# A change to a kernel

A Trainium2 kernel in raw Bass. Each change is traced through the code before it is run; then its result is given, and at the end why.

## The inputs

From the reference program:

~~~python
D_MODEL = 1024
BATCH = 1
SEQ = 1024
DEPTH = 2
DEC_BATCH = 8
DEC_SEQ = 1
PAST_LEN = 8192
PAGE_SIZE = 128
N_EVEN = (DEPTH + 1) // 2
N_ODD = DEPTH // 2
POOL_WINDOWS = (2, 4, 8, 16)
N_POOL_GROUPS = len(POOL_WINDOWS)
D_POOL = D_MODEL
POOL_GROUP = D_POOL // N_POOL_GROUPS
POOL_BUF = max(POOL_WINDOWS) - 1
D_CONV = D_MODEL
CONV_K = 3
EVEN_IN = 2 * D_POOL + 4 * D_CONV
EVEN_MIX = D_POOL + D_CONV
SSM_EXPAND = 2
D_INNER = SSM_EXPAND * D_MODEL
SSM_HEAD_DIM = 64
SSM_HEADS = D_INNER // SSM_HEAD_DIM
SSM_GROUPS = 4
SSM_HEADS_PER_GROUP = SSM_HEADS // SSM_GROUPS
SSM_STATE = 128
SSM_CONV_K = 4
SSM_CONV_DIM = D_INNER + 2 * SSM_GROUPS * SSM_STATE
ODD_IN = D_INNER + SSM_CONV_DIM + SSM_HEADS
SSM_CHUNK = 128
N_MEM = 256
XA_HEADS = 4
XA_HEAD_DIM = D_MODEL // XA_HEADS
EPS = 1e-6
kernel_name = 'pool_conv_ssd_memxattn_decoder_step'
~~~

The reference program's inputs, by name, type and shape:

~~~text
x_prompt: float32 [1, 1024, 1024]
x_sample: float32 [8, 1, 1024]
mem_prompt: float32 [1, 256, 1024]
cache_mem_k: float32 [2, 8, 256, 4, 256]
cache_mem_v: float32 [2, 8, 256, 4, 256]
state_pool: float32 [1, 8, 15, 1024]
state_conv: float32 [1, 8, 2, 1024]
state_ssm_conv: float32 [1, 8, 3, 3072]
state_ssm: float32 [1, 8, 32, 64, 128]
norm_mix: float32 [2, 1024]
norm_xa: float32 [2, 1024]
norm_final: float32 [1024]
w_in_even: float32 [1, 1024, 6144]
pool_w: float32 [1, 4, 256, 256]
pool_scale: float32 [1, 1024]
conv_w: float32 [1, 3, 1024]
w_out_even: float32 [1, 2048, 1024]
w_in_odd: float32 [1, 1024, 5152]
ssm_conv_w: float32 [1, 4, 3072]
ssm_conv_b: float32 [1, 3072]
dt_bias: float32 [1, 32]
a_log: float32 [1, 32]
d_skip: float32 [1, 32]
ssm_norm: float32 [1, 2048]
w_out_odd: float32 [1, 2048, 1024]
w_xa_q: float32 [2, 1024, 1024]
w_xa_k: float32 [2, 1024, 1024]
w_xa_v: float32 [2, 1024, 1024]
w_xa_o: float32 [2, 1024, 1024]
~~~

## The kernel

This version passes the check below. Parts that the changes do not touch are left out, as marked.

~~~python
from contextlib import ExitStack, contextmanager
import numpy as np
import concourse.bass as bass
from concourse import mybir
F32 = mybir.dt.float32
F32R = mybir.dt.float32r
ALU = mybir.AluOpType
ACT = mybir.ActivationFunctionType
AX = mybir.AxisListType.X
ds = bass.ds
P = 128
D = 1024
KT = D // P
TP = 1024
NB = 8
T = TP + NB
NCH = 3
CH = T // NCH
TT = TP // P
NM = 256
MT = NM // P
HEADS, HD = 4, 256
# ... lines 23 to 47 left out
class Tally:
    def __init__(self):
        self.slot = [0, 0]
        self.result = 0
        self.taken = [0, 0]
        self.turn = 0
# ... lines 54 to 56 left out
        self.turn = 1 - s
# ... lines 58 to 60 left out
    def next(self, a):
        self.result += 1
        self.taken[a] += 1
        self.made[1 + a] += 1
        return a, self.result, self.taken[a]
    @contextmanager
    def loop(self, eng, lo, hi, units, results):
        was = [*self.slot], self.result, [*self.taken]
        with eng.Fori(lo, hi) as g:
            n = g - lo if lo else g
            self.slot = [v + n * (units // 2) for v in was[0]]
            self.result = was[1] + n * sum(results)
            self.taken = [v + n * r for v, r in zip(was[2], results)]
            self.made = [0, 0, 0]
            yield g
            assert self.made[0] in (0, units) and self.made[1:] in ([0, 0], [*results]), (self.made, units, results)
        n = hi - lo
        self.slot = [v + n * (units // 2) for v in was[0]]
        self.result = was[1] + n * sum(results)
        self.taken = [v + n * r for v, r in zip(was[2], results)]
def build(nc, ins, outs, scratch):
    ctx = ExitStack()
    with ctx:
        def sb(name, shape, dt=F32):
            return ctx.enter_context(nc.sbuf_tensor(name, shape, dt))
        def sem(name):
            return ctx.enter_context(nc.semaphore(name))
# ... lines 88 to 133 left out
        y_hi = a("y_hi", [P, 2, T], F32R)
        y_lo = a("y_lo", [P, 2, T], F32R)
# ... lines 136 to 153 left out
        q_hi = a("q_hi", [P, 2, T], F32R)
        q_lo = a("q_lo", [P, 2, T], F32R)
        kv_raw = a("kv_raw", [P, 2, 512])
        kv_hi = a("kv_hi", [P, 2, 512], F32R)
        kv_lo = a("kv_lo", [P, 2, 512], F32R)
        prob = a("prob", [P, 2, NM])
        pt_hi = a("pt_hi", [P, MT, 512], F32R)
        pt_lo = a("pt_lo", [P, MT, 512], F32R)
        cache = a("cache", [P, NB * MT, HD])
        q_bc = a("q_bc", [P, NB, HD])
        mx = a("mx", [P, 8])
        nmx = a("nmx", [P, 8])
        rsum = a("rsum", [P, 8])
# ... lines 167 to 173 stand in the diff
        dta = a("dta", [P, 9, G * E])
        acs_n = a("acs_n", [P, TT, G * E])
        acs_e = a("acs_e", [P, TT, G * E])
        dta_hi = a("dta_hi", [P, TT, G * E], F32R)
        dta_lo = a("dta_lo", [P, TT, G * E], F32R)
        dtb = a("dtb", [P, 16, NB])
# ... lines 180 to 233 left out
        acc = [ctx.enter_context(nc.psum_tensor(f"acc{i}", [P, NCH * 512], F32)) for i in range(2)]
        M0 = ctx.enter_context(nc.psum_tensor("M0", [P, 512], F32))
        M1 = ctx.enter_context(nc.psum_tensor("M1", [P, 512], F32))
        MS = [M0, M1]
        def a3(s):
            return acc[s][:, :].rearrange("p (n c) -> p n c", c=512)[:, :, 0:CH]
        def t3(ap):
            return ap.rearrange("p (n c) -> p n c", c=CH)
        ident_r, tri_r, mask_r = table[:, C_ID:C_ID + P], table[:, C_TRI:C_TRI + P], table[:, C_MASK:C_MASK + 512]
        ident, tri = ident_r.bitcast(F32), tri_r.bitcast(F32)
# ... lines 244 to 249 left out
        result = sem("result")
        moved = [sem("moved0"), sem("moved1")]
# ... lines 252 to 257 left out
        attended = sem("attended")
# ... lines 259 to 282 left out
        exped = sem("exped")
# ... lines 284 to 287 left out
        k_loaded = sem("k_loaded")
# ... lines 289 to 291 left out
        kv_split = sem("kv_split")
# ... lines 293 to 296 left out
        mix_done = sem("mix_done")
        mixed_out = sem("mixed_out")
        mm_ready = sem("mm_ready")
        mx_ready = sem("mx_ready")
# ... lines 301 to 303 left out
        prob_ready = sem("prob_ready")
        prob_turned = sem("prob_turned")
        pt_hi_ready = sem("pt_hi_ready")
        pt_ready = sem("pt_ready")
# ... lines 308 to 310 left out
        q_hi_ready = sem("q_hi_ready")
        qbc_done = sem("qbc_done")
        qbc_ready = sem("qbc_ready")
# ... lines 314 to 322 left out
        scored = sem("scored")
        smix_done = sem("smix_done")
# ... lines 325 to 328 left out
        spt_ready = sem("spt_ready")
# ... lines 330 to 332 left out
        ss_ready = sem("ss_ready")
# ... lines 334 to 340 left out
        sy_hi_ready = sem("sy_hi_ready")
# ... lines 342 to 348 left out
        v_loaded = sem("v_loaded")
# ... lines 350 to 354 left out
        xy_ready = sem("xy_ready")
        y_back = sem("y_back")
        y_hi_ready = sem("y_hi_ready")
        y_ready = sem("y_ready")
        y_ready2 = sem("y_ready2")
        y_stored = [sem("y_stored0"), sem("y_stored1")]
        y_turned = sem("y_turned")
        ydiag_done = sem("ydiag_done")
        yn_ready = sem("yn_ready")
        ynat_ready = sem("ynat_ready")
        yoff_done = sem("yoff_done")
# ... lines 366 to 371 stand in the diff
            t = Tally()
            def load(src, kb):
                s, n = t.unit()
                if not isinstance(n, int) or n > 1:
                    sp.wait_ge(w_split[s], n - 1)
                sp.dma_start(w_raw[:, s].rearrange("p (k n) -> p k n", k=kb), src).then_inc(w_loaded[s], 16)
            def columns(w, at):
                load(w.rearrange("(k p) n -> p k n", p=P)[:, :, ds(at, P)], KT)
            def out_rows(w, chunk, kb):
                wide = 1024 // kb
                for i in range(D // wide):
                    load(w.rearrange("(k p) n -> p k n", p=P)[:, ds(chunk * kb, kb), i * wide:(i + 1) * wide], kb)
            sp.dma_start(table_in[:, :], ins["constants"]).then_inc(tables, 16)
            row = 0
            for src, n in ((ins["norm_mix"].rearrange("l (j p) -> (l j) p", p=P), 16),
# ... lines 387 to 392 left out
                sp.dma_start(p_in[row:row + n, 0, :], src).then_inc(tables, 16)
                row += n
            sp.dma_start(p_in[0:96, 1, :], ins["ssm_conv_w"].rearrange("l k (j p) -> (l k j) p", p=P)).then_inc(tables, 16)
            for i in range(MT):
                sp.dma_start(x_in[:, i, :], ins["mem_prompt"][0, i * P:(i + 1) * P, :]).then_inc(x_loaded[i], 16)
            with sp.Fori(0, TT // 2) as m:
                for i in range(2):
                    sp.wait_ge(result, 2 * m + i + 2)
                    sp.dma_start(x_in[:, i, :], ins["x_prompt"][0].rearrange("(a p) d -> a p d", p=P)[ds(2 * m + i, 1)]
                                 .rearrange("a p d -> (a p) d")).then_inc(x_loaded[i], 16)
            sp.wait_ge(result, TT + 2)
            sp.dma_start(x_in[0:NB, 0, :], ins["x_sample"].rearrange("b s d -> (b s) d")).then_inc(x_loaded[0], 16)
            for l in range(2):
                for w in (ins["w_xa_k"], ins["w_xa_v"]):
                    if l == 0 and w is ins["w_xa_k"]:
                        columns(w[0], 0)
                        columns(w[0], P)
                        with t.loop(sp, 1, 4, 2, (1, 1)) as i:
                            for s in range(2):
                                columns(w[0], (2 * i + s) * P)
                    else:
                        with t.loop(sp, 0, 4, 2, (1, 1)) as i:
                            for s in range(2):
                                columns(w[l], (2 * i + s) * P)
            def cross(l):
# ... lines 418 to 427 stand in the diff
                columns(we, g * 256)
                columns(we, g * 256 + P)
                if first:
                    sp.wait_ge(sq_ready, 1)
                else:
                    sp.wait_ge(pw_split, g)
                sp.dma_start(pw_raw[:, :].rearrange("p (k n) -> p k n", k=2),
                             ins["pool_w"][0].rearrange("g (k p) n -> p (g k) n", p=P)[:, ds(2 * g, 2), :]).then_inc(pw_loaded, 16)
                if not first:
                    out_rows(wo, g - 1, 2)
                columns(we, D + g * 256)
# ... lines 439 to 453 left out
            wi, wo = ins["w_in_odd"][0], ins["w_out_odd"][0]
            st_in = ins["state_ssm"][0].rearrange("b h p n -> b (h p) n").rearrange("b (a p) n -> b p a n", p=P)
            st_to = outs["ssm_sample"][0].rearrange("b h p n -> b (h p) n").rearrange("b (a p) n -> b p a n", p=P)
            def state_load(g, q):
                for b in range(2):
                    sp.dma_start(st[:, q % 2, b], st_in[2 * q + b, :, ds(XT * g, XT), :]).then_inc(st_loaded[q % 2], 16)
            def state_store(g, q):
                sp.wait_ge(st_new, NB // 2 * g + q + 1)
                for b in range(2):
                    sp.dma_start(st_to[2 * q + b, :, ds(XT * g, XT), :], st[:, q % 2, b]).then_inc(st_stored[q % 2], 16)
            def ssm_units(g, last):
                for i in range(XT):
                    columns(wi, D_INNER + g * 512 + i * P)
                for q in range(2):
                    sp.wait_ge(st_stored[q], 64 * g + 1)
# ... lines 469 to 489 left out
            for i in range(TT + 1):
                rows = P if i < TT else NB
                sp.wait_ge(y_ready, i + 1)
                dst = outs["y_prompt"][0, i * P:(i + 1) * P, :] if i < TT else outs["y_sample"].rearrange("b s d -> (b s) d")
                sp.dma_start(dst, y_out[0:rows, i % 2, :]).then_inc(y_stored[i % 2], 16)
            for q in range(2):
                sp.wait_ge(y_stored[q], 16 * ((TT + 2 - q) // 2))
                sp.wait_ge(st_stored[q], 64 * G + 1)
        @block.gpsimd
        def _(pool):
            t = Tally()
            zcol = zero[:, 0:1]
            def split_to(raw_ap, hi, lo, width, done):
                pool.tensor_tensor(hi, raw_ap, zcol.to_broadcast([P, width]), ALU.add).then_inc(w_hi_done, 1)
                halves[0] += 1
                pool.wait_ge(w_hi_done, halves[0])
                pool.tensor_tensor(lo, raw_ap, hi.bitcast(F32), ALU.subtract).then_inc(done, 1)
            halves = [0]
            @contextmanager
            def loop(lo, hi, units, results, splits):
                was = halves[0]
                with t.loop(pool, lo, hi, units, results) as i:
                    halves[0] = was + (i - lo if lo else i) * splits
                    yield i
                halves[0] = was + (hi - lo) * splits
            def split(count=1):
                for _ in range(count):
                    s, n = t.unit()
                    pool.wait_ge(w_loaded[s], 16 * n)
                    pool.wait_ge(w_used[s], n)
                    split_to(w_raw[:, s, :], w_hi[:, s, :], w_lo[:, s, :], 1024, w_split[s])
            def cross(l):
                def memory(h):
                    pool.wait_ge(kv_loaded, 32 * (HEADS * l + h + 1))
                    pool.wait_ge(attended, HEADS * l + h + 1)
                    for i in range(2):
# ... lines 526 to 535 stand in the diff
            with loop(0, 16, 2, (1, 1), 0) as _:
                t.unit()
                t.unit()
            def pool_group(g, first):
                split(2)
# ... lines 541 to 543 left out
                split(2 if first else 4)
            pool_group(0, True)
            with loop(1, 4, 6, (7, 7), 7) as g:
# ... lines 547 to 552 left out
            def ssm_group(g, last):
                def sample(q):
# ... lines 555 to 569 left out
                    pool.tensor_tensor(st[:, b], st[:, b], bx[:, :], ALU.add).then_inc(st_new, 1)
# ... lines 571 to 583 left out
        def _(pe):
            t = Tally()
            ALL = ds(0, T)
            def three(w_h, w_l, m_h, m_l):
                return ((w_h, m_h), (w_h, m_l), (w_l, m_h))
            def take(extra=None):
                s, n = t.unit()
                pe.wait_ge(w_split[s], n)
                marks = [w_used[1 - s]] + ([extra] if extra is not None else [])
                return s, marks
            def begin(a):
                a, r, k = t.next(a)
                pe.wait_ge(moved[a], k)
                return a
# ... lines 598 to 600 left out
            def project(a, extra=None, wait_k=None):
                s, marks = take(extra)
                begin(a)
                project_part(a, s, marks, range(KT), wait_k)
            def project_part(a, s, marks, ks, wait_k=None):
                for k in ks:
                    if wait_k is not None:
                        pe.wait_ge(lo_ready, wait_k + k + 1)
                    w = slice(k * P, (k + 1) * P)
                    for j, (wt, mv) in enumerate(three(w_hi, w_lo, h_hi, h_lo)):
                        for n in range(NCH):
                            ins = pe.matmul(acc[a][:, n * 512:n * 512 + CH], wt[:, s, w], mv[:, k, n * CH:(n + 1) * CH],
                                            start=(k == 0 and j == 0), stop=(k == KT - 1 and j == 2))
                            if k == KT - 1 and j == 2 and n == NCH - 1:
                                ins.then_inc(result, 1)
                            else:
                                mark(ins, marks)
            def out_project(kb, hi, lo, first=None, sets=(0, 1)):
                wide = 1024 // kb
                if first is not None:
                    pe.wait_ge(*first)
                m = 0
                for i in range(D // wide):
                    s, marks = take()
                    for j in range(wide // P):
                        a = begin(sets[m % 2])
                        m += 1
                        for k in range(kb):
                            at = k * wide + j * P
                            for q, (wt, mv) in enumerate(three(w_hi, w_lo, hi, lo)):
                                for n in range(NCH):
                                    ins = pe.matmul(acc[a][:, n * 512:n * 512 + CH], wt[:, s, at:at + P],
                                                    mv[:, k, n * CH:(n + 1) * CH],
                                                    start=(k == 0 and q == 0), stop=(k == kb - 1 and q == 2))
                                    if k == kb - 1 and q == 2 and n == NCH - 1:
                                        ins.then_inc(result, 1)
                                    else:
                                        mark(ins, marks)
            def all_moved(a):
                pe.wait_ge(moved[a], t.taken[a] + 1)
# ... lines 641 to 687 left out
            def memory_tile(a):
                s, marks = take()
# ... lines 690 to 713 left out
            def pool_products(g):
                for i in range(2):
# ... lines 716 to 719 left out
                    for k in range(2):
                        at = k * 256 + i * P
# ... lines 722 to 726 left out
                    ins.then_inc(result, 1)
# ... lines 728 to 738 left out
            with t.loop(pe, 0, 4, 10, (8, 8)) as g:
                project(0)
                project(1)
                project(0)
                out_project(2, y_hi, y_lo, (y_ready2, 2 * g + 8), (1, 0))
                for a in (1, 0, 1, 0, 1):
                    project(a)
            out_project(2, y_hi, y_lo, (y_ready2, 16))
            def rows_out(parts):
                begin(1)
                for n, (src, width, lo) in enumerate(parts):
                    for i in range(KT):
# ... lines 751 to 791 stand in the diff
                        for k in range(2):
                            at = b * HD + k * P
                            for j, src in enumerate((q_hi, q_lo)):
                                ins = pe.matmul(MS[r % 2][:, at:at + P],
# ... lines 796 to 816 stand in the diff
                                    start=True, stop=True)
# ... lines 818 to 846 stand in the diff
            for i in range(3):
                state_rows(sc_rows, 24, 8 * i, i % 2)
            project_pair((1, 0), None, 2 * KT)
            s, marks = take()
            begin(1)
            project_part(1, s, marks, range(0, 4))
            pe.wait_ge(dt_padded, 1)
            for i in range(TT + 1):
                ins = pe.transpose(M0[:, i * 32:(i + 1) * 32], dt_rows[96:128, i * P:(i + 1) * P], ident[96:128, 96:128])
            ins.then_inc(dt_done, 1)
            project_part(1, s, marks, range(4, KT))
            pe.wait_ge(dta_ready, 1)
            pe.matmul(M1[:, 0:256], tri, dta[:, 0:TT, :].rearrange("p c h -> p (c h)"), start=True, stop=True).then_inc(acs_done, 1)
            for j, src in enumerate((dt_all, dta)):
                for i in range(16):
                    at = j * P + i * NB
# ... lines 863 to 868 left out
            def ssm_group(g, last):
# ... lines 870 to 916 left out
                def sample_spread(q):
                    pe.wait_ge(y_back, 8 * g + 2 * q + 2)
                    for j in range(2):
                        for b in range(2):
                            at = (2 * j + b) * P
                            ins = pe.matmul(M0[:, at:at + P], bc[:, j, TP + 2 * q + b:TP + 2 * q + b + 1].to_broadcast([P, P]),
                                            ident, start=True, stop=True)
# ... lines 924 to 926 left out
                for c in range(TT):
                    first_stage(c)
                    if c % 2 == 0:
                        s, marks = take()
# ... lines 931 to 972 left out
        def _(act):
            t = Tally()
            def copy(out, in_, done):
                return act.activation(out, in_, ACT.Copy).then_inc(done, 1)
# ... lines 977 to 1024 left out
            def root(where, dst, n):
                a, r, _ = where
# ... lines 1027 to 1042 left out
            def out_chunk():
                for m in range(KT):
                    t.next(m % 2)
# ... lines 1046 to 1054 left out
            def pool_group(g, first):
                for i in range(2):
                    a, r, _ = t.next(i)
# ... lines 1058 to 1066 left out
                for i in range(2):
                    a, r, _ = t.next(i)
# ... lines 1069 to 1077 left out
            def conv_pair(g):
                for i in range(2):
                    a, r, _ = t.next(0)
# ... lines 1081 to 1084 left out
                    a, r, _ = t.next(0)
                    act.wait_ge(result, r)
                    act.activation(t3(c_gate[:, i, :]), a3(a), ACT.Silu).then_inc(moved[a], 1)
# ... lines 1088 to 1098 left out
            def rows_from(parts):
                a, r, _ = t.next(1)
                act.wait_ge(result, r)
# ... lines 1102 to 1104 left out
                act.wait_ge(moved[a], t.taken[a] + 1)
# ... lines 1106 to 1111 left out
            def cross(l, n_th, waits, rows):
                norm(n_th, waits, before=rows)
                act.wait_ge(stored, 16 * (7 if l == 0 else 13))
                kt = scratch[l].rearrange("(a p) m -> p a m", p=P)
                vn = outs["mem_v"][l, 0].rearrange("(a p) h d -> p a h d", p=P)
                ck = ins["cache_mem_k"][l].rearrange("b (m p) h d -> p (b m) h d", p=P)
                cv_ = ins["cache_mem_v"][l].rearrange("b (m p) h d -> p (b m) h d", p=P)
                def load_memory(h):
                    act.dma_start(kv_raw[:, 0, :].rearrange("p (a m) -> p a m", a=2), kt[:, ds(2 * h, 2), :]).then_inc(kv_loaded, 16)
                    act.dma_start(kv_raw[:, 1, :].rearrange("p (a d) -> p a d", a=2),
# ... lines 1122 to 1134 stand in the diff
                        copy(q_bc[:, 2 * r:2 * r + 2, :], MS[r % 2][:, :].rearrange("p (b d) -> p b d", b=2), qbc_ready)
# ... lines 1136 to 1150 stand in the diff
                            if j >= 4:
# ... lines 1152 to 1188 stand in the diff
            act.dma_start(bias_bc[:, 0, :], ins["dt_bias"].partition_broadcast(P).rearrange("p a h -> p (a h)")).then_inc(dp_loaded, 16)
            act.dma_start(bias_bc[:, 1, :], ins["a_log"].partition_broadcast(P).rearrange("p a h -> p (a h)")).then_inc(dp_loaded, 16)
            act.dma_start(sc_rows[0:24, :], ins["state_ssm_conv"][0].rearrange("b t c -> (b t) c")).then_inc(sc_loaded, 16)
            act.dma_start(bias_bc[:, 2, :], ins["d_skip"].partition_broadcast(P).rearrange("p a h -> p (a h)")).then_inc(dp_loaded, 16)
            norm(3, waits)
            for i in range(3):
                t.next(i % 2)
            a, r, _ = t.next(1)
            act.wait_ge(result, r)
            copy(t3(dt_rows[96:128, 0:T]), a3(a)[96:128], moved[a])
            def conv_in(a, n):
                a, r, _ = t.next(a)
                act.wait_ge(result, r)
# ... lines 1202 to 1211 left out
            act.activation(bias_bc[:, 1, :], bias_bc[:, 1, :], ACT.Exp).then_inc(a_ready, 1)
# ... lines 1213 to 1215 left out
            act.activation(dte[:, :, :], dte[:, :, :], ACT.Exp, scale=-1.0).then_inc(dt_step, 1)
# ... lines 1217 to 1221 left out
            act.activation(acs_e[:, :, :], M1[:, 0:256].rearrange("p (c h) -> p c h", c=TT), ACT.Exp).then_inc(acs_e_ready, 1)
            act.wait_ge(dtb_done, 1)
            act.activation(dab[:, :, :], M0[:, P:2 * P].rearrange("p (a b) -> p a b", b=NB), ACT.Exp).then_inc(dab_ready, 1)
            conv_finish(bc[:, 0, :], 36, 1)
            conv_tile(1, bc[:, 1, :], 37, 2)
            def ssm_group(g, last):
# ... lines 1228 to 1244 left out
                for c in range(TT):
                    chunk(c)
                    if c % 2:
                        a, r, _ = t.next(0)
# ... lines 1249 to 1287 left out
            for i in range(TT + 1):
                a, r, _ = t.next(i % 2 ^ 1)
# ... lines 1290 to 1297 left out
        def _(dve):
            t = Tally()
            steps, made = [0], [0]
            def step(ins):
                ins.then_inc(dve_step, 1)
                steps[0] += 1
                made[0] += 1
                dve.wait_ge(dve_step, steps[0])
            @contextmanager
            def loop(lo, hi, units, results, per):
                was, made[0] = steps[0], 0
                with t.loop(dve, lo, hi, units, results) as i:
                    steps[0] = was + (i - lo if lo else i) * per
                    yield i
                    assert made[0] == per, made
                steps[0] = was + (hi - lo) * per
# ... lines 1314 to 1365 left out
            def norm(n_th, gain, adds=True, rows=None, rows_out=False):
# ... lines 1367 to 1387 left out
                split = n_th < 5
# ... lines 1389 to 1405 left out
            def add_chunk(sets=(0, 1)):
                for m in range(KT):
                    add_tile(m, sets[m % 2])
# ... lines 1409 to 1432 left out
            for g in range(4):
# ... lines 1434 to 1441 left out
                for i in range(2):
                    j = 2 * g + i
                    dve.wait_ge(moved[i], t.taken[i] + 1)
                    a, r, _ = t.next(i)
                    dve.wait_ge(result, r)
                    dve.scalar_tensor_tensor(out=t3(y32[:, :]), in0=a3(a), scalar=prm_col(PRM_PSC + j), in1=t3(gate[:, i, :]),
                                             op0=ALU.mult, op1=ALU.mult).then_inc(moved[a], 1)
                    dve.wait_ge(y_hi_ready, j + 1)
                    dve.tensor_tensor(y_lo[:, i, :], y32[:, :], y_hi[:, i, :].bitcast(F32), ALU.subtract).then_inc(y_ready2, 1)
                    dve.wait_ge(y_ready2, j + 1)
            step(dve.memset(cv[:, :, 0:2], 0.0))
            def conv_tile(i, j):
                t.next(0)
                a, r, _ = t.next(1)
                dve.wait_ge(moved[0], t.taken[0] + 1)
                dve.wait_ge(result, r)
                dve.tensor_tensor(t3(cv[:, i, 2:2 + T]), a3(a), t3(c_sb[:, :]), ALU.mult).then_inc(moved[a], 1)
                dve.wait_ge(moved[a], t.taken[a] + 1)
                taps = [prm_col(PRM_CW + 8 * k + j) for k in range(3)]
                state = st_conv[:, j, :].rearrange("p (b s) -> p b s", b=NB)
                dve.tensor_scalar(cc[:, 0:TP], cv[:, i, 0:TP], taps[0], None, ALU.mult).then_inc(cv_ready, 1)
# ... lines 1463 to 1472 left out
                if i == 0:
                    add_chunk((1, 0))
                a, r, _ = t.next(1)
                dve.wait_ge(result, r)
                dve.wait_ge(moved[0], gate_moved)
                dve.tensor_tensor(t3(cy32[:, i, :]), a3(a), t3(cc[:, :]), ALU.mult).then_inc(moved[a], 1)
                dve.wait_ge(moved[a], t.taken[a] + 1)
                dve.tensor_tensor(cy32[:, i, :], cy32[:, i, :], c_gate[:, i, :], ALU.mult).then_inc(cy32_ready, 1)
                dve.wait_ge(y_hi_ready, 8 + j + 1)
                dve.tensor_tensor(y_lo[:, i, :], cy32[:, i, :], y_hi[:, i, :].bitcast(F32), ALU.subtract).then_inc(y_ready2, 1)
            for g in range(4):
                for i in range(2):
# ... lines 1485 to 1508 stand in the diff
                            j = i - 1
                            dve.wait_ge(exped, 8 * n + j + 1)
# ... lines 1511 to 1534 stand in the diff
                    dve.tensor_scalar(s4[0:NB, 1:2], s4[0:NB, 0:1], -HD ** -0.5, None, ALU.mult).then_inc(snmx_ready, 1)
                    dve.wait_ge(s_exped, n + 1)
# ... lines 1537 to 1565 stand in the diff
                    take_rows(st_sc[:, 8 * i:8 * i + 8, :], NB * 3, i % 2)
            norm(3, PRM_MIX + KT, rows=conv_state)
            dve.memset(dt_rows[96:128, T:9 * P], 0.0).then_inc(dt_padded, 1)
            t.next(1)
            step(dve.memset(raw[:, 0:3], 0.0))
            sw = prm[:, PRM_SW:PRM_SW + 96].rearrange("p (k j) -> p k j", k=4)
            def gather(lo, n, taps, bias, state, src):
                step(dve.tensor_copy(g_prm[:, taps:taps + 4 * n].rearrange("p (k j) -> p k j", k=4), sw[:, :, ds(src, n)]))
                step(dve.tensor_copy(g_prm[:, bias:bias + n], prm[:, ds(PRM_SB + src, n)]))
                step(dve.tensor_copy(g_st[:, state:state + n, :], st_sc[:, ds(src, n), :]))
# ... lines 1576 to 1578 left out
            def taps_in(a, n, dst, taps, n_tiles, i, state, keep):
                dve.wait_ge(moved[a], n)
# ... lines 1581 to 1601 left out
            dve.tensor_tensor(dtx[:, :, :], M0[:, 0:9 * 32].rearrange("p (i h) -> p i h", h=32),
                              bias_bc[:, 0, :].unsqueeze(1).to_broadcast([P, 9, 32]), ALU.add).then_inc(dtx_ready, 1)
# ... lines 1604 to 1743 left out
    arrays, ins, outs = {}, {}, {}
# ... lines 1745 to 1747 left out
        ins[name] = nc.dram_tensor(f"in_{name}", a.shape, _mybir.dt.from_np(a.dtype), kind="ExternalInput").ap()
# ... lines 1749 to 1756 left out
~~~

## The check

Each version is built for the chip and then run in the instruction-level simulator with its race detector on. The run must end, and the outputs must be finite and agree with the reference within bounds. A version can fail by a data race, a semaphore race, a deadlock, NaN or inf, wrong values, a read of memory that it has not written, or a refusal by the build. The simulator fills memory that was never written with NaN and refuses most reads of bytes that still belong to an earlier tile.

## Change 1, to the kernel above

~~~diff
--- before.py
+++ after.py
@@ -167,7 +167,7 @@
         rinv = a("rinv", [P, 8])
         ss = a("ss", [P, MT, NB])
         sp = a("sp", [P, NM])
-        spt = a("spt", [P, MT, NB])
+        spt = a("spt", [P, MT, NB * NB])
         s4 = a("s4", [P, 4])
         a = Area(work)
         dt_all = a("dt_all", [P, 9, G * E])
@@ -366,6 +366,8 @@
         yz_ready = sem("yz_ready")
         zeroed = sem("zeroed")
         rows_copied = sem("rows_copied")
+        so_ready = sem("so_ready")
+        so_turned = sem("so_turned")
         block = ctx.enter_context(nc.Block())
         @block.sync
         def _(sp):
@@ -418,10 +420,10 @@
                 wq, wo = ins["w_xa_q"][l], ins["w_xa_o"][l]
                 columns(wq, 0)
                 columns(wq, P)
-                with t.loop(sp, 1, HEADS, 4, (5, 5)) as h:
-                    columns(wq, h * HD)
-                    columns(wq, h * HD + P)
-                    out_rows(wo, h - 1, 2)
+                with t.loop(sp, 0, HEADS - 1, 4, (6, 4)) as h:
+                    columns(wq, (h + 1) * HD)
+                    columns(wq, (h + 1) * HD + P)
+                    out_rows(wo, h, 2)
                 out_rows(wo, HEADS - 1, 2)
             we, wo = ins["w_in_even"][0], ins["w_out_even"][0]
             def pool_units(g, first):
@@ -526,10 +528,10 @@
                         split_to(kv_raw[:, i, :], kv_hi[:, i, :], kv_lo[:, i, :], 512, kv_split)
                 split(2)
                 memory(0)
-                with loop(1, HEADS, 4, (5, 5), 6) as h:
-                    split(2)
-                    memory(h)
-                    split(2)
+                with loop(0, HEADS - 1, 4, (6, 4), 6) as h:
+                    split(3)
+                    memory(h + 1)
+                    split()
                 split(2)
             pool.memset(zero[:, :], 0.0).then_inc(zeroed, 1)
             pool.wait_ge(zeroed, 1)
@@ -751,41 +753,22 @@
                         ins = pe.matmul(acc[1][32 * n:32 * n + width, i * P:(i + 1) * P], src[:, lo + i, :], ident,
                                         start=True, stop=True)
                 ins.then_inc(result, 1)
-            def attention(l, h):
+            def attention(l, h, last):
                 n = HEADS * l + h
-                pe.wait_ge(kv_split, 2 * n + 2)
-                all_moved(0)
-                all_moved(1)
-                score = [acc[0][:, 0:NM], acc[0][:, 512:512 + NM]]
                 turned = [acc[1][:, 0:NM], acc[1][:, 512:512 + NM]]
-                mixed = [acc[0][:, 1024:1536], acc[1][:, 1024:1536]]
-                def scores(i):
-                    if i >= 2:
-                        pe.wait_ge(exped, 8 * n + i - 1)
-                    for k in range(2):
-                        for j, (a, b) in enumerate(three(q_hi, q_lo, kv_hi, kv_lo)):
-                            ins = pe.matmul(score[i % 2], a[:, k, i * P:(i + 1) * P], b[:, 0, k * NM:(k + 1) * NM],
-                                            start=(k == 0 and j == 0), stop=(k == 1 and j == 2))
-                    ins.then_inc(scored, 1)
-                def turn(i):
-                    pe.wait_ge(prob_ready, 8 * n + i + 1)
-                    if i >= 2:
-                        pe.wait_ge(pt_ready, 8 * n + i - 1)
-                    for j in range(MT):
-                        ins = pe.transpose(turned[i % 2][:, j * P:(j + 1) * P], prob[:, i % 2, j * P:(j + 1) * P], ident)
-                    ins.then_inc(prob_turned, 1)
-                def mix(half):
-                    pe.wait_ge(pt_ready, 8 * n + 4 * half + 4)
-                    for k in range(2):
-                        if half:
-                            pe.wait_ge(mixed_out, 4 * n + k + 1)
-                        for m in range(MT):
-                            for j, (a, b) in enumerate(three(kv_hi, kv_lo, pt_hi, pt_lo)):
-                                at = m * HD + k * P
-                                ins = pe.matmul(mixed[k], a[:, 1, at:at + P], b[:, m, :],
-                                                start=(m == 0 and j == 0), stop=(m == 1 and j == 2))
-                        ins.then_inc(mix_done, 1)
-                for r in range(4):
+                mixed = acc[1][:, 1024:1536]
+                unit = [0]
+                def queries(i, ks, extra=None):
+                    if last:
+                        return
+                    marks = []
+                    if ks[0] == 0:
+                        unit[0], marks = take()
+                        begin(0)
+                    if extra is not None:
+                        marks = [extra]
+                    project_part(0, unit[0], marks, ks)
+                def spread(r):
                     if r >= 2:
                         pe.wait_ge(qbc_ready, 4 * n + r - 1)
                     for b in range(2):
@@ -796,21 +779,63 @@
                                                 src[:, k, TP + 2 * r + b:TP + 2 * r + b + 1].to_broadcast([P, P]), ident_r,
                                                 start=(j == 0), stop=(j == 1))
                     ins.then_inc(qbc_done, 1)
+                def scores(i):
+                    if i >= 2:
+                        pe.wait_ge(exped, 8 * n + i - 1)
+                    else:
+                        pe.wait_ge(qbc_ready, 4 * n + 3 + i)
+                    for k in range(2):
+                        for j, (a, b) in enumerate(three(q_hi, q_lo, kv_hi, kv_lo)):
+                            ins = pe.matmul(MS[i % 2][:, 0:NM], a[:, k, i * P:(i + 1) * P], b[:, 0, k * NM:(k + 1) * NM],
+                                            start=(k == 0 and j == 0), stop=(k == 1 and j == 2))
+                    ins.then_inc(scored, 1)
+                def turn(i):
+                    pe.wait_ge(prob_ready, 8 * n + i + 1)
+                    if i >= 2:
+                        pe.wait_ge(pt_ready, 8 * n + i - 1)
+                    for j in range(MT):
+                        ins = pe.transpose(turned[i % 2][:, j * P:(j + 1) * P], prob[:, i % 2, j * P:(j + 1) * P], ident)
+                    ins.then_inc(prob_turned, 1)
+                def mix(half, k):
+                    pe.wait_ge(pt_ready, 8 * n + 4 * half + 4)
+                    if half or k:
+                        pe.wait_ge(mixed_out, 4 * n + 2 * half + k)
+                    for m in range(MT):
+                        for j, (a, b) in enumerate(three(kv_hi, kv_lo, pt_hi, pt_lo)):
+                            at = m * HD + k * P
+                            ins = pe.matmul(mixed, a[:, 1, at:at + P], b[:, m, :],
+                                            start=(m == 0 and j == 0), stop=(m == 1 and j == 2))
+                    ins.then_inc(mix_done, 1)
+                pe.wait_ge(kv_split, 2 * n + 2)
+                all_moved(0)
+                all_moved(1)
+                spread(0)
+                spread(1)
+                queries(0, (0,))
+                spread(2)
+                spread(3)
                 for i in range(TT + 2):
                     if i < TT:
                         scores(i)
+                    if i == 6:
+                        mix(0, 0)
+                        queries(0, (7,))
+                        mix(0, 1)
                     if i >= 2:
                         turn(i - 2)
-                    if i == 5:
-                        mix(0)
-                mix(1)
-                pe.wait_ge(mixed_out, 4 * n + 4)
-            def sample_turn(n):
+                    if i < 6:
+                        queries(0, (i + 1,))
+                    elif i >= TT:
+                        queries(1, (2 * i - 16, 2 * i - 15))
+                mix(1, 0)
+                queries(1, (4,))
+                mix(1, 1)
+                queries(1, (5,), attended)
                 pe.wait_ge(ss_ready, n + 1)
                 for m in range(MT):
                     ins = pe.transpose(M0[0:NB, m * P:(m + 1) * P], ss[:, m, :], ident)
                 ins.then_inc(ss_turned, 1)
-            def sample_mix(n):
+                queries(1, (6,))
                 pe.wait_ge(sp_ready, n + 1)
                 for m in range(MT):
                     ins = pe.matmul(M1[:, m * NB:(m + 1) * NB], sp[0:NB, m * P:(m + 1) * P], ident[0:NB, 0:NB],
@@ -818,29 +843,26 @@
                 ins.then_inc(sp_turned, 1)
                 pe.wait_ge(spt_ready, n + 1)
                 pe.wait_ge(v_loaded, 16 * n + 16)
+                for b in range(NB):
+                    for m in range(MT):
+                        ins = pe.matmul(M0[0:NB, 0:HD], spt[:, m, b * NB:(b + 1) * NB], cache[:, b * MT + m, :],
+                                        start=(b == 0 and m == 0), stop=(b == NB - 1 and m == MT - 1))
+                ins.then_inc(smix_done, 1)
+                queries(1, (7,))
+                pe.wait_ge(so_ready, n + 1)
                 for k in range(2):
-                    for b in range(NB):
-                        for m in range(MT):
-                            ins = pe.matmul(M0[:, k * NB + b:k * NB + b + 1], cache[:, b * MT + m, k * P:(k + 1) * P],
-                                            spt[:, m, b:b + 1], start=(m == 0), stop=(m == 1))
-                ins.then_inc(smix_done, 1)
+                    ins = pe.matmul(M1[:, k * NB:(k + 1) * NB], sp[0:NB, k * P:(k + 1) * P], ident[0:NB, 0:NB],
+                                    start=True, stop=True)
+                ins.then_inc(so_turned, 1)
+                pe.wait_ge(mixed_out, 4 * n + 4)
+                out_project(2, y_hi, y_lo, (xy_ready, n + 1), (0, 1) if last else (1, 0))
             def cross(l, n_th, rows):
                 rows_out(rows)
                 norm(n_th)
                 project_pair((0, 1), attended, KT * (n_th - 1))
-                attention(l, 0)
-                with t.loop(pe, 1, HEADS, 4, (5, 5)) as h:
-                    n = HEADS * l + h - 1
-                    project(0, attended)
-                    sample_turn(n)
-                    project(1)
-                    sample_mix(n)
-                    out_project(2, y_hi, y_lo, (xy_ready, n + 1))
-                    attention(l, h)
-                n = HEADS * l + HEADS - 1
-                sample_turn(n)
-                sample_mix(n)
-                out_project(2, y_hi, y_lo, (xy_ready, n + 1))
+                with t.loop(pe, 0, HEADS - 1, 4, (6, 4)) as h:
+                    attention(l, h, False)
+                attention(l, HEADS - 1, True)
             cross(0, 2, ((u_keep, 23, 0), (c_keep, 10, 0)))
             norm(3)
             pe.wait_ge(sc_loaded, 16)
@@ -1122,13 +1144,11 @@
                                   vn[:, :, ds(h, 1), :].rearrange("p a h d -> p a (h d)")).then_inc(kv_loaded, 16)
                 def load_cache(src, h, done):
                     act.dma_start(cache[:, :, :], src[:, :, ds(h, 1), :].rearrange("p b h d -> p b (h d)")).then_inc(done, 16)
-                def queries(h, before):
-                    for i in range(2):
-                        a, r, _ = t.next(i)
-                        act.wait_ge(result, r)
-                        copy(t3(q_hi[:, i, :]), a3(a), q_hi_ready)
-                        before(i)
-                def attention(h):
+                def queries(i, a):
+                    a, r, _ = t.next(a)
+                    act.wait_ge(result, r)
+                    copy(t3(q_hi[:, i, :]), a3(a), q_hi_ready)
+                def attention(h, last):
                     n = HEADS * l + h
                     for r in range(4):
                         act.wait_ge(qbc_done, 4 * n + r + 1)
@@ -1136,15 +1156,19 @@
                     def mix_out(half):
                         for k in range(2):
                             act.wait_ge(mix_done, 4 * n + 2 * half + k + 1)
-                            copy(y_hi[:, k, half * 512:half * 512 + 512],
-                                 (acc[0] if k == 0 else acc[1])[:, 1024:1536], y_hi_ready)
+                            copy(y_hi[:, k, half * 512:half * 512 + 512], acc[1][:, 1024:1536], y_hi_ready)
                     for i in range(TT + 2):
                         if i < TT:
                             if i >= 2:
                                 act.wait_ge(prob_turned, 8 * n + i - 1)
                             act.wait_ge(nmx_ready, 8 * n + i + 1)
-                            act.activation(prob[:, i % 2, :], acc[0][:, (i % 2) * 512:(i % 2) * 512 + NM], ACT.Exp,
+                            act.activation(prob[:, i % 2, :], MS[i % 2][:, 0:NM], ACT.Exp,
                                            bias=nmx[:, i:i + 1], scale=HD ** -0.5, accum_out=rsum[:, i:i + 1]).then_inc(exped, 1)
+                        if i == 0 and not last:
+                            act.wait_ge(kv_split, 2 * n + 2)
+                            load_memory(h + 1)
+                        if i == 6:
+                            mix_out(0)
                         if i >= 2:
                             j = i - 2
                             act.wait_ge(prob_turned, 8 * n + j + 1)
@@ -1152,37 +1176,32 @@
                                 act.wait_ge(mix_done, 4 * n + 2)
                             copy(pt_hi[:, :, (j % 4) * P:(j % 4 + 1) * P],
                                  acc[1][:, (j % 2) * 512:(j % 2) * 512 + NM].rearrange("p (m t) -> p m t", m=2), pt_hi_ready)
-                        if i == 7:
-                            mix_out(0)
+                        if i == TT:
+                            if not last:
+                                queries(0, 0)
+                            act.wait_ge(ss_ready, n + 1)
+                            load_cache(cv_, h, v_loaded)
                     mix_out(1)
-                def sample_exp(n):
                     act.wait_ge(snmx_ready, n + 1)
                     act.activation(sp[0:NB, :], M0[0:NB, 0:NM], ACT.Exp, bias=s4[0:NB, 1:2], scale=HD ** -0.5,
                                    accum_out=s4[0:NB, 2:3]).then_inc(s_exped, 1)
-                def sample_out(n):
                     act.wait_ge(smix_done, n + 1)
-                    copy(y_hi[:, :, TP:T], M0[:, 0:2 * NB].rearrange("p (k b) -> p k b", k=2), sy_hi_ready)
+                    copy(sp[0:NB, :], M0[0:NB, 0:HD], so_ready)
+                    if not last:
+                        load_cache(ck, h + 1, k_loaded)
+                        queries(1, 0)
+                    act.wait_ge(so_turned, n + 1)
+                    copy(y_hi[:, :, TP:T], M1[:, 0:2 * NB].rearrange("p (k b) -> p k b", k=2), sy_hi_ready)
                 load_memory(0)
                 act.wait_ge(lo_ready, 8 * n_th)
                 load_cache(ck, 0, k_loaded)
-                queries(0, lambda i: None)
-                attention(0)
-                with t.loop(act, 1, HEADS, 4, (5, 5)) as h:
-                    n = HEADS * l + h - 1
-                    act.wait_ge(kv_split, 2 * n + 2)
-                    load_memory(h)
-                    act.wait_ge(ss_ready, n + 1)
-                    load_cache(cv_, h - 1, v_loaded)
-                    queries(h, lambda i: sample_exp(n) if i == 0 else None)
-                    sample_out(n)
-                    load_cache(ck, h, k_loaded)
-                    out_chunk()
-                    attention(h)
-                n = HEADS * l + HEADS - 1
-                act.wait_ge(ss_ready, n + 1)
-                load_cache(cv_, HEADS - 1, v_loaded)
-                sample_exp(n)
-                sample_out(n)
+                queries(0, 0)
+                queries(1, 1)
+                with t.loop(act, 0, HEADS - 1, 4, (6, 4)) as h:
+                    attention(h, False)
+                    for m in range(KT):
+                        t.next((m + 1) % 2)
+                attention(HEADS - 1, True)
                 out_chunk()
             cross(0, 2, waits, mixer_rows)
             waits = x_tiles()
@@ -1485,24 +1504,21 @@
                     conv_tile(i, 2 * g + i)
             def cross(l, n_th, gain):
                 norm(n_th, gain, rows_out=True)
-                def queries():
-                    for i in range(2):
-                        n = q_at[0] + i + 1
-                        a, r, _ = t.next(i)
-                        dve.wait_ge(q_hi_ready, n)
-                        dve.tensor_tensor(t3(q_lo[:, i, :]), a3(a), t3(q_hi[:, i, :].bitcast(F32)), ALU.subtract).then_inc(moved[a], 1)
-                        yield i
-                def attention(n):
+                def queries(i, a, n):
+                    a, r, _ = t.next(a)
+                    dve.wait_ge(q_hi_ready, 2 * n + i + 1)
+                    dve.tensor_tensor(t3(q_lo[:, i, :]), a3(a), t3(q_hi[:, i, :].bitcast(F32)), ALU.subtract).then_inc(moved[a], 1)
+                def attention(n, last):
                     def mix_out(half):
                         for k in range(2):
                             cols = slice(half * 512, half * 512 + 512)
                             dve.wait_ge(y_hi_ready, 16 + 4 * n + 2 * half + k + 1)
-                            dve.tensor_tensor(y_lo[:, k, cols], (acc[0] if k == 0 else acc[1])[:, 1024:1536],
+                            dve.tensor_tensor(y_lo[:, k, cols], acc[1][:, 1024:1536],
                                               y_hi[:, k, cols].bitcast(F32), ALU.subtract).then_inc(mixed_out, 1)
                     for i in range(TT + 2):
                         if i < TT:
                             dve.wait_ge(scored, 8 * n + i + 1)
-                            dve.tensor_reduce(mx[:, i:i + 1], acc[0][:, (i % 2) * 512:(i % 2) * 512 + NM], AX, ALU.max).then_inc(mx_ready, 1)
+                            dve.tensor_reduce(mx[:, i:i + 1], MS[i % 2][:, 0:NM], AX, ALU.max).then_inc(mx_ready, 1)
                             dve.wait_ge(mx_ready, 8 * n + i + 1)
                             dve.tensor_scalar(nmx[:, i:i + 1], mx[:, i:i + 1], -HD ** -0.5, None, ALU.mult).then_inc(nmx_ready, 1)
                         if 1 <= i <= TT:
@@ -1511,24 +1527,27 @@
                             dve.reciprocal(rinv[:, j:j + 1], rsum[:, j:j + 1]).then_inc(rinv_ready, 1)
                             dve.wait_ge(rinv_ready, 8 * n + j + 1)
                             dve.tensor_scalar(prob[:, j % 2, :], prob[:, j % 2, :], rinv[:, j:j + 1], None, ALU.mult).then_inc(prob_ready, 1)
+                        if i == 6:
+                            mix_out(0)
                         if i >= 2:
                             j = i - 2
                             dve.wait_ge(pt_hi_ready, 8 * n + j + 1)
                             cols = slice((j % 4) * P, (j % 4 + 1) * P)
                             dve.tensor_tensor(pt_lo[:, :, cols], acc[1][:, (j % 2) * 512:(j % 2) * 512 + NM].rearrange("p (m t) -> p m t", m=2),
                                               pt_hi[:, :, cols].bitcast(F32), ALU.subtract).then_inc(pt_ready, 1)
-                        if i == 7:
-                            mix_out(0)
+                        if i < NB:
+                            if i == 0:
+                                dve.wait_ge(k_loaded, 16 * n + 16)
+                                dve.wait_ge(qbc_ready, 4 * n + 4)
+                            for m in range(MT):
+                                kb = cache[:, i * MT + m, :]
+                                ins = dve.tensor_tensor_reduce(out=kb, in0=kb, in1=q_bc[:, i, :], scale=1.0, scalar=0.0,
+                                                               op0=ALU.mult, op1=ALU.add, accum_out=ss[:, m, i:i + 1])
+                            if i == NB - 1:
+                                ins.then_inc(ss_ready, 1)
+                        if i == TT and not last:
+                            queries(0, 0, n + 1)
                     mix_out(1)
-                    dve.wait_ge(k_loaded, 16 * n + 16)
-                    dve.wait_ge(qbc_ready, 4 * n + 4)
-                    for b in range(NB):
-                        for m in range(MT):
-                            kb = cache[:, b * MT + m, :]
-                            ins = dve.tensor_tensor_reduce(out=kb, in0=kb, in1=q_bc[:, b, :], scale=1.0, scalar=0.0,
-                                                           op0=ALU.mult, op1=ALU.add, accum_out=ss[:, m, b:b + 1])
-                    ins.then_inc(ss_ready, 1)
-                def sample_max(n):
                     dve.wait_ge(ss_turned, n + 1)
                     dve.tensor_reduce(s4[0:NB, 0:1], M0[0:NB, 0:NM], AX, ALU.max).then_inc(smx_ready, 1)
                     dve.wait_ge(smx_ready, n + 1)
@@ -1537,29 +1556,21 @@
                     dve.reciprocal(s4[0:NB, 3:4], s4[0:NB, 2:3]).then_inc(srinv_ready, 1)
                     dve.wait_ge(srinv_ready, n + 1)
                     dve.tensor_scalar(sp[0:NB, :], sp[0:NB, :], s4[0:NB, 3:4], None, ALU.mult).then_inc(sp_ready, 1)
-                def sample_out(n):
                     dve.wait_ge(sp_turned, n + 1)
-                    dve.tensor_copy(spt[:, :, :], M1[:, 0:MT * NB].rearrange("p (m b) -> p m b", m=MT)).then_inc(spt_ready, 1)
+                    dve.tensor_copy(spt[:, :, 0:NB * NB:NB + 1], M1[:, 0:MT * NB].rearrange("p (m b) -> p m b", m=MT)).then_inc(spt_ready, 1)
+                    if not last:
+                        queries(1, 0, n + 1)
                     dve.wait_ge(sy_hi_ready, n + 1)
-                    dve.tensor_tensor(y_lo[:, :, TP:T], M0[:, 0:2 * NB].rearrange("p (k b) -> p k b", k=2),
+                    dve.tensor_tensor(y_lo[:, :, TP:T], M1[:, 0:2 * NB].rearrange("p (k b) -> p k b", k=2),
                                       y_hi[:, :, TP:T].bitcast(F32), ALU.subtract).then_inc(xy_ready, 1)
                 n = HEADS * l
-                q_at = [2 * n]
-                for _ in queries():
-                    pass
-                attention(n)
-                with t.loop(dve, 1, HEADS, 4, (5, 5)) as h:
-                    n = HEADS * l + h
-                    q_at[0] = 2 * n
-                    for i in queries():
-                        if i == 0:
-                            sample_max(n - 1)
-                    sample_out(n - 1)
-                    add_chunk()
-                    attention(n)
-                n = HEADS * l + HEADS - 1
-                sample_max(n)
-                sample_out(n)
+                queries(0, 0, n)
+                queries(1, 1, n)
+                step(dve.memset(spt[:, :, :], 0.0))
+                with t.loop(dve, 0, HEADS - 1, 4, (6, 4)) as h:
+                    attention(HEADS * l + h, False)
+                    add_chunk((1, 0))
+                attention(HEADS * l + HEADS - 1, True)
             cross(0, 2, PRM_XA)
             def conv_state():
                 for i in range(3):
~~~

### Trace

1. The hunks, in order.
   - `spt` grows from `NB` to `NB * NB` columns per `m`, which is 448 more bytes per partition.
   - New semaphores `so_ready` and `so_turned`.
   - SP: the loop becomes 0..2 with results (6, 4), same unit order.
   - Pool: the loop becomes `split(3)`, `memory(h + 1)`, `split()`.
   - PE: attention is rewritten. Scores go to M0/M1, turned blocks to banks 0 and 1 of acc[1], and one `mixed` in bank 2 of acc[1]. The next head's query projection runs in pieces in acc[0]. The sample mix becomes [8, 256] in M0, turned back through M1.
   - ACT and DVE: the same reordering, with `mix_out(0)` moved from i = 7 to i = 6. Cache work moves into the loop, and `spt` is cleared once per `cross`.

2. Tally counts. PE takes two query units and two units from `out_project(2, ...)` (wide = 512, 1024 // 512 = 2), so 4 units. Results are `begin(0)` twice plus 8 alternating, giving (6, 4). ACT calls `t.next(0)` twice and then `t.next((m + 1) % 2)` eight times: (6, 4). DVE calls queries on 0 twice plus `add_chunk((1, 0))`: (6, 4). The loop assertion holds.

3. Weight slots. SP loads q0, q1, o0, o1, and PE takes q0, q1, o0, o1. Pool splits q0, q1, o0, then memory, then o1, so `halves` per trip is 3 + 2 + 1 = 6, as passed. Is there a cycle through `memory(h + 1)` sitting before o1? It waits for `attended`, which comes from `queries(1, (5,), attended)`. That step needs only q1, already split, and o1 is needed only after o0. No cycle there.

4. `attended` for l = 0: 1 from `project_pair`, then 2, 3, 4 from heads 0 to 2. `memory(3)` wants 4. The increment sits on a matmul issued after `mix(1, 1)`, the last reader of `kv_hi`. The Trainium skill's TensorE page says that matmuls complete in program order, so the overwrite is covered.

5. Score banks. `spread` r = 2 and 3 fill M0 and M1. `scores(0)` waits for `qbc_ready` 4n + 3 and `scores(1)` for 4n + 4, so both banks have been copied out. `scores(i)` from i = 2 waits for `exped` 8n + i - 1; the exp itself follows the max through `nmx_ready`, so both readers are done.

6. Next head's queries in acc[0]. ACT writes `q_hi[:, 0]` at i = 8. Could `scores(7)` still read it? ACT passed `nmx_ready` 8n + 8 at i = 7, and DVE produced that after `scored` 8n + 8. That orders the write. PE's second `begin(0)` at i = 8 needs `moved[0]`, which DVE gives at i = 8 after `turn(6)`; PE issues `turn(6)` before it. This order is consistent.

7. Sample mix. The slice `0:NB * NB:NB + 1` names columns 0, 9, ..., 63, eight of them; column block b therefore has only its column b nonzero. Who writes the rest? `step(dve.memset(spt[:, :, :], 0.0))` does, before the first head. Row b of M0 then receives only sample b. The [8, 256] result goes to `sp[0:NB, :]`, with NM = HD = 256. Its earlier readers finish before `smix_done`, since PE issued the `sp_turned` matmuls before.

8. First trips of the score loop, per head, with values relative to 8n.
   - PE at i = 2: `scores(2)`, then `turn(0)`.
   - ACT at i = 2: waits for `prob_turned` 1 (`turn(0)`), then exp(2).
   - `turn(j)` adds one to `prob_turned`, so `turn(j)` completes value j + 1. `turn(i - 2)` is in PE's trip i, and ACT's exp(i) waits for `prob_turned` i - 1, which is exactly that turn.
   
   Up to i = 5 PE does `scores(i)` then `turn(i - 2)`. `turn(3)` at i = 5 brings `prob_turned` to 4, ACT runs exp(5), copies `pt_hi` for j = 3, and DVE raises `pt_ready` to 4. The pipeline moves.

9. The middle trip i = 6 on PE, in issue order:
   - `scores(6)`, waiting for `exped` 5, which is met;
   - `mix(0, 0)`, waiting for `pt_ready` 4, met, then `mix_done` 4n + 1;
   - `queries(0, (7,))`;
   - `mix(0, 1)`, whose `if half or k: pe.wait_ge(mixed_out, 4 * n + 2 * half + k)` asks for `mixed_out` 4n + 1;
   - only then `turn(4)`, the one that brings `prob_turned` to 5.

10. Who raises `mixed_out` to 4n + 1? DVE's `mix_out(0)` at its i = 6, after `dve.wait_ge(y_hi_ready, 16 + 4 * n + 2 * half + k + 1)`, which is 16 + 4n + 1. Before that DVE needs `exped` 6 for j = 5, which ACT gave in trip 5; so DVE reaches `mix_out(0)` and waits for `y_hi_ready`.

11. Who raises `y_hi_ready` to 16 + 4n + 1? ACT's `mix_out(0)` under `if i == 6:`. In the same trip ACT first runs the block `if i < TT`, which begins `if i >= 2: act.wait_ge(prob_turned, 8 * n + i - 1)`. At i = 6 that is 8n + 5. Could it be met earlier? By PE's trip 5 the turns done are `turn(0)` to `turn(3)`, which make 8n + 4. The fifth is `turn(4)`, behind `mix(0, 1)` on PE's queue.

12. The ring is closed: PE waits for `mixed_out` 4n + 1, DVE waits for `y_hi_ready` 16 + 4n + 1, ACT waits for `prob_turned` 8n + 5, and PE's own later `turn(4)` is the only source. Can ACT issue `mix_out(0)` ahead of its wait? The waits are written in the instruction stream of that engine, and `mix_out(0)` stands after the exp. In the old code `mix(0)` followed `turn(i - 2)` at i = 5 and wrote two banks, needing no `mixed_out` in the first half. Reducing `mixed` to one bank introduced that wait, and `turn(4)` stands behind it. This happens with n = 0, the first head, on every schedule.

13. Remaining places, briefly. `mix(1, 1)` waits for `mixed_out` 4n + 3, with ACT's `mix_out(1)` after its last trip and no turn still owed; that one runs. The `spt` growth shifts only `s4` in its area as printed; the area total lies in left-out lines. The memset follows DVE's wait for both query projections, which PE finished after all its earlier work; what aliases that area lies in left-out lines.

14. Weighing. One fault is certain on every schedule and is met in the first head of the first cross-attention: PE, ACT and DVE each wait for the next. No earlier fault follows from the printed lines, so the run is forecast to stop there without finishing.

Verdict before the run: it deadlocks (chance of passing: 3 in 100).

### Result

The version deadlocked.

~~~text
DeadlockException: Deadlock detected!
simulate(): machine quiescent with 19 timeline(s) still parked — deadlock:
  Core 0: PE waits for DVE, DVE waits for ACT, ACT waits for PE.
  The program has branches, so an instruction said to be still to come may never run.
  Core 0: PE is stuck at I-4024 (Matmult, kernel.py:806): mixed_out (Sem158) is 0 and must be >= 1. DVE I-11566 (TensorTensor, kernel.py:1516) would add 1, but DVE is stuck at it; 15 more instructions would add to it.
  Core 0: DVE is stuck at I-11
~~~

## Trying a fix

Steps 9 to 12 found this. The message's PE line, `mixed_out` 0 wanting 1 with n = 0, is the wait of `mix(0, 1)`; its summary gives the same PE, DVE, ACT ring. The rest is cut. `turn(4)` must precede both mixes on PE; one `mixed` bank can stay.

~~~diff
--- before.py
+++ after.py
@@ -818,10 +818,10 @@
                     if i < TT:
                         scores(i)
+                    if i >= 2:
+                        turn(i - 2)
                     if i == 6:
                         mix(0, 0)
                         queries(0, (7,))
                         mix(0, 1)
-                    if i >= 2:
-                        turn(i - 2)
                     if i < 6:
                         queries(0, (i + 1,))
~~~

`turn(4)` needs `prob_ready` 8n + 5 and `pt_ready` 8n + 3, both given in trip 5. ACT then passes exp(6) and reaches `mix_out(0)`, and DVE frees the bank. ACT's copy for j = 4 still waits for `mix_done` 4n + 2, so `pt_hi` is safe. No count or space changes. What remains is a fault hidden behind the first, such as the `spt` memset over an aliased area or marks in left-out lines. Chance of passing: 80 in 100.

The patched version passed the check.

The run confirms that with `turn(4)` ahead of the mixes the ring is gone, and that no second fault showed in the simulator; the patched version was not run on a chip. The patch cures the fault and keeps the single bank. It gives up `mix(0, 0)` ahead of `turn(4)`. "must precede both mixes" is too strong: only `mix(0, 1)` waits for `mixed_out`. "both given in trip 5" is wrong for `pt_ready` 8n + 3, which DVE gives in trip 4.

## Why change 1 failed

The rule, from the code: an engine may not wait for an increment that depends on an instruction placed later in its own stream. Before the change, two banks let the first half mix without waiting for a copy out. By the Trainium skill's page on debugging hangs, unsatisfiable semaphore waits hang a kernel, so a chip would stall too (not run).

The trace in hindsight. Steps 9 to 12 decided it and hold. Step 4 leaned on the left-out body of `mark` for where `attended` is raised, and step 13 left open the area total and what aliases `spt`. The patched version keeps those lines and passes, which settles them for the simulator only.

To carry over. When a change makes two results share one place, such as a PSUM bank, and so adds a wait between them, list what each engine must pass, in its own program order, before it can free the place, and check that none of it depends on an instruction that stands after the wait on the waiting engine.
